# A change to a kernel

A Trainium2 kernel in Tile. Each change is traced through the code before it is run; then its result is given, and at the end why.

## The inputs

From the reference program:

~~~python
D_MODEL = 1024
BATCH = 1
SEQ = 1024
DEPTH = 1
CHUNK = 64
LEFT_CHUNKS = 8
BAND = (LEFT_CHUNKS + 1) * CHUNK
ATT_HEADS = 8
ATT_HEAD_DIM = 64
ATT_WIDTH = ATT_HEADS * ATT_HEAD_DIM
MAX_REL_DIST = 128
SGU_CHUNK = 128
SGU_GROUPS = 4
SGU_WIDTH = 512
SGU_GROUP_DIM = SGU_WIDTH // SGU_GROUPS
N_BRANCHES = 2
IN_WIDTH = 3 * ATT_WIDTH + 2 * SGU_WIDTH + N_BRANCHES * D_MODEL
D_FF = -(-(8 * D_MODEL) // (3 * 256)) * 256
EPS = 1e-6
kernel_name = "hybrid_chunk_attn_sgu_block"
_first_inputs = setup_inputs
_narrow_inputs = setup_inputs
~~~

The reference program's inputs, by name, type and shape:

~~~text
x: float32 [1, 1024, 1024]
norm_mix: float32 [1, 1024]
w_in: float32 [1, 1024, 4608]
att_rel_bias: float32 [1, 8, 257]
sgu_norm_gain: float32 [1, 512]
sgu_norm_bias: float32 [1, 512]
sgu_w: float32 [1, 4, 128, 128]
sgu_b: float32 [1, 4, 128]
w_br_att: float32 [1, 512, 1024]
w_br_sgu: float32 [1, 512, 1024]
b_gate: float32 [1, 2, 1024]
w_out: float32 [1, 1024, 1024]
norm_ffn: float32 [1, 1024]
w_ffn_in: float32 [1, 1024, 5632]
w_ffn_out: float32 [1, 2816, 1024]
norm_final: float32 [1024]
~~~

## The kernel

This version passes the check below. Parts that the changes do not touch are left out, as marked.

~~~python
from contextlib import ExitStack
import numpy as np
import concourse.bass as bass
import concourse.tile as tile
from concourse import mybir
from concourse._compat import with_exitstack
from concourse.masks import make_identity
F32 = mybir.dt.float32
F32R = mybir.dt.float32r
AF = mybir.ActivationFunctionType
OP = mybir.AluOpType
P = 128
D = 1024
S = 1024
KB = D // P
HALF = 512
NT = S // P
HEADS = 8
DH = 64
PAIRS = HEADS // 2
BANDT = 5
GROUPS = 4
DFF = 2816
FB = DFF // P
PARTS = 3
LAST = FB - 6 * PARTS
EPS = 1e-6
NEG = -1e30
GELU_A = 0.044715
GELU_C = 0.7978845608028654
@with_exitstack
def encoder_block(ctx: ExitStack, tc: tile.TileContext, xT, w_in, w_v, w_vs, w_att, w_sgu, w_out,
                  w_ffn_in, w_ffn_out, rel, sgu_wT, sgu_rows, sgu_b, vecs, out):
    nc = tc.nc
    PSUM = bass.MemoryType.PSUM
    const = ctx.enter_context(tc.tile_pool(name="const", bufs=1))
    slots = ctx.enter_context(tc.tile_pool(name="slots", bufs=36))
    wpool = ctx.enter_context(tc.tile_pool(name="wpool", bufs=2))
    tmps = ctx.enter_context(tc.tile_pool(name="tmps", bufs=5))
    small = ctx.enter_context(tc.tile_pool(name="small", bufs=4))
    dram = ctx.enter_context(tc.tile_pool(name="dram", bufs=1, space=bass.MemoryType.DRAM))
    mixer = ctx.enter_context(ExitStack())
    more = mixer.enter_context(tc.tile_pool(name="more", bufs=3))
    ps_d = ctx.enter_context(tc.tile_pool(name="ps_d", bufs=3, space=PSUM))
    banks = ctx.enter_context(ExitStack())
    ps_w = banks.enter_context(tc.tile_pool(name="ps_w", bufs=1, space=PSUM))
    ctx.enter_context(tc.manual_schedule())
    def slot(name, shape=(P, S), dt=F32, pool=slots):
        return pool.tile(list(shape), dt, name=name, tag="slot")
    def tmp(name, shape=(P, HALF), dt=F32):
        return tmps.tile(list(shape), dt, name=name, tag="tmp")
    psum = {"wide": ps_w, "dense": [ps_d], "n": 0}
    def dense_ps(name):
        pools = psum["dense"]
        psum["n"] += 1
        return pools[psum["n"] % len(pools)].tile([P, HALF], F32, name=name, tag="dense")
    def wide_ps(name, tag, shape=(P, S)):
        if psum["wide"] is None:
            return dense_ps(name)
        return psum["wide"].tile(list(shape), F32, name=name, tag=tag)
    units = []
    def block(name, src, cols, keep=None):
        units.append(dict(name=name, src=src, cols=cols, keep=keep))
        return units[-1]
    state = {"dma": 0, "split": 0}
    def two_slots(name, pool=slots):
        return [slot(f"{name}_{part}", dt=F32R, pool=pool) for part in ("hi", "lo")]
    def hi_lo_slot(name):
        t = slot(name, (P, 2, HALF), F32R)
        return t[:, 0], t[:, 1]
    def weight_parts(name, pool=wpool):
        return [pool.tile([P, D], F32R, name=f"{name}_{part}", tag=part) for part in ("hi", "lo")]
    def dma_to(n):
        while state["dma"] < min(n, len(units)):
            u = units[state["dma"]]
            u["raw"] = wpool.tile([P, u["cols"]], F32, name=u["name"] + "_raw", tag="raw")
            nc.sync.dma_start(u["raw"], u["src"])
            state["dma"] += 1
    def split_to(n):
        while state["split"] < min(n, len(units)):
            u = units[state["split"]]
            dma_to(state["split"] + 1)
            u["hi"], u["lo"] = (u["keep"] or weight_parts)(u["name"])
            u["hi"], u["lo"] = u["hi"][:, :u["cols"]], u["lo"][:, :u["cols"]]
            nc.scalar.copy(u["hi"], u["raw"])
            nc.gpsimd.tensor_tensor(out=u["lo"], in0=u["raw"], in1=u["hi"].bitcast(F32), op=OP.subtract)
            state["split"] += 1
    def begin(u):
        n = units.index(u)
        split_to(n + 1)
        dma_to(n + 3)
        split_to(n + 2)
    def split(dst, src, lo_engine=None):
        hi, lo = dst
        nc.scalar.copy(hi, src)
        (lo_engine or nc.gpsimd).tensor_tensor(out=lo, in0=src, in1=hi.bitcast(F32), op=OP.subtract)
    def passes(u, k, rhs):
        hi, lo = rhs
        wh, wl = u["hi"][:, k * P:(k + 1) * P], u["lo"][:, k * P:(k + 1) * P]
        return ((wh, hi), (wh, lo), (wl, hi))
    def half_unit(u, rhs, s, ps):
        kc = len(rhs)
        for k in range(kc):
            for i, (w, x) in enumerate(passes(u, k, rhs[k])):
                nc.tensor.matmul(ps, w, x[:, s], start=k == 0 and i == 0, stop=k == kc - 1 and i == 2)
                yield
    pending = []
    def late_ops(keep, n=None):
        while len(pending) > keep and n != 0:
            if next(pending[0], 0) == 0:
                pending.pop(0)
            elif n is not None:
                n -= 1
    def dense(u, rhs, evac):
        begin(u)
        for half in range(2):
            ps = dense_ps(f"{u['name']}_{half}")
            s = slice(half * HALF, (half + 1) * HALF)
            late_ops(1)
            yield from half_unit(u, rhs, s, ps)
            ops = evac(half, s, ps)
            if ops is not None:
                pending.append(ops)
    def drain(*gens):
        for g in gens:
            for _ in g:
                pass
    qw, kw, uw = {}, {}, {}
    for j in range(PAIRS):
        qw[j] = block(f"wq{j}", w_in[j], D)
        kw[j] = block(f"wk{j}", w_in[4 + j], D)
        if j == 0:
            vw = [block(f"wv{i}", w_v[i], D, keep=two_slots) for i in range(4)]
    for g in range(GROUPS):
        uw[g] = block(f"wu{g}", w_in[8 + g], D)
    gw = {}
    bw = {}
    for b, wb in enumerate((w_att, w_sgu)):
        for j in range(KB):
            gw[b, j] = block(f"wg{b}_{j}", w_in[12 + 8 * b + j], D)
            bw[b, j] = block(f"wb{b}_{j}", wb[j], HALF)
            if b == 0 and j == 1:
                vsw = [block(f"wvs{i}", w_vs[i], D, keep=lambda n, i=i: two_slots(n, late if i < 3 else more)) for i in range(4)]
    ow = [[block(f"wo{half}_{j}", w_out[j], D) for j in range(KB)] for half in range(2)]
    vec = const.tile([P, 40], F32, name="vec")
    nc.scalar.dma_start(vec, vecs)
    g_mix, g_ffn, g_fin, b_gate = vec[:, 0:8], vec[:, 8:16], vec[:, 16:24], vec[:, 24:40]
    ident = const.tile([P, P], F32, name="ident")
    make_identity(nc, ident)
    ones = const.tile([P, 1], F32, name="ones")
    nc.gpsimd.memset(ones, 1.0)
    minus_half = const.tile([P, NT], F32, name="minus_half")
    nc.gpsimd.memset(minus_half, -0.5)
    def inverse_rms(name, ss, n):
        a = small.tile([P, n], F32, name=name + "_a", tag="rms_a")
        y = small.tile([P, n], F32, name=name + "_y", tag="rms_y")
        t = small.tile([P, n], F32, name=name + "_t", tag="rms_t")
        nc.vector.tensor_scalar(a, ss, 1.0 / D, EPS, op0=OP.mult, op1=OP.add)
        return newton(y, a, t)
    def newton(y, a, t):
        nc.gpsimd.tensor_tensor(out=y, in0=a, in1=minus_half[:, :a.shape[1]], op=OP.pow)
        nc.vector.scalar_tensor_tensor(t, y, -0.5, y, op0=OP.mult, op1=OP.mult)
        nc.vector.tensor_tensor(out=t, in0=t, in1=a, op=OP.mult)
        nc.vector.scalar_tensor_tensor(y, t, 1.5, y, op0=OP.add, op1=OP.mult)
        return y
    def sum_features(name, acc, n, tag="v"):
        ps = wide_ps(name, tag, (P, HALF if tag == "v" else S))
        for i in range(n):
            nc.tensor.matmul(ps[:, i:i + 1], acc[:, i * P:(i + 1) * P], ones, start=True, stop=True)
        return ps[:, :n]
    def spread(cols, ps, n):
        for i in range(n):
            nc.tensor.transpose(ps[:, i * P:(i + 1) * P], cols[:, i:i + 1].to_broadcast([P, P]), ident)
    xg = []
    acc = slot("acc")
    def load_x(k):
        xk = slot(f"x{k}")
        nc.sync.dma_start(xk, xT[k * P:(k + 1) * P, :])
        hi, lo = slot(f"xh{k}", dt=F32R), slot(f"xl{k}", dt=F32R)
        xg.append((hi, lo))
        nc.scalar.activation(hi, xk, AF.Copy, scale=g_mix[:, k:k + 1])
        return xk
    def square_x(k, xk):
        hi, lo = xg[k]
        nc.vector.scalar_tensor_tensor(lo, xk, g_mix[:, k:k + 1], hi.bitcast(F32), op0=OP.mult, op1=OP.subtract)
        q = acc if k == 0 else slot(f"xq{k}")
        nc.scalar.activation(q, xk, AF.Square)
        if k:
            nc.vector.tensor_tensor(out=acc, in0=acc, in1=q, op=OP.add)
    def load_first(u, c0, c1):
        s = slice(c0, c1)
        if c0 == 0:
            for part in ("raw", "hi", "lo"):
                u[part] = wpool.tile([P, D], F32 if part == "raw" else F32R, name=u["name"] + part, tag=part)
        nc.sync.dma_start(u["raw"][:, s], u["src"][:, s])
        nc.scalar.copy(u["hi"][:, s], u["raw"][:, s])
        nc.gpsimd.tensor_tensor(out=u["lo"][:, s], in0=u["raw"][:, s], in1=u["hi"][:, s].bitcast(F32), op=OP.subtract)
    warm = small.tile([P, 1], F32, name="warm", tag="warm", bufs=1)
    nc.scalar.activation(warm, ones, AF.Square)
# ... lines 200 to 208 left out
    for k in range(2, KB):
        square_x(k, load_x(k))
        if k >= 6:
            split_to(k - 3)
    dma_to(6)
    split_to(6)
    first = [dense_ps("q0a"), dense_ps("q0b"), dense_ps("k0a"), wide_ps("k0b", "v", (P, HALF))]
    for k in range(KB):
        for i, u in enumerate((qw[0], kw[0])):
            for n, (w, x) in enumerate(passes(u, k, xg[k])):
                for half in range(2):
                    nc.tensor.matmul(first[2 * i + half], w, x[:, half * HALF:(half + 1) * HALF],
                                     start=k == 0 and n == 0, stop=k == KB - 1 and n == 2)
    ss = sum_features("ss1", acc, NT, "t")
    def project(ps, pieces, t):
        for k in range(KB):
            u, i = pieces[k // 2], k % 2
            wh, wl = (u[part][:, i * HALF:(i + 1) * HALF] for part in ("hi", "lo"))
            hi, lo = (x[:, t * P:(t + 1) * P] for x in xg[k])
            for n, (a, b) in enumerate(((hi, wh), (hi, wl), (lo, wh))):
                nc.tensor.matmul(ps, a, b, start=k == 0 and n == 0, stop=k == KB - 1 and n == 2)
                yield
    dma_to(6)
    split_to(6)
    v = [(slot(f"vh{i}", (P, 2, HALF), F32R), slot(f"vl{i}", (P, 2, HALF), F32R)) for i in range(NT // 2)]
    rstd = slot("rstd")
    rstd_tok = const.tile([P, NT], F32, name="rstd_tok")
    def head_operands(j):
        return {n: slot(f"{n}{j}", dt=F32R) for n in ("qa", "qb", "ka", "kb", "kl")}
    def q_evac(o):
        def evac(half, s, ps):
            t = tmp("qt")
            nc.vector.scalar_tensor_tensor(t, ps, DH ** -0.5, rstd[:, s], op0=OP.mult, op1=OP.mult)
            yield 1
            nc.scalar.copy(o["qa"][:DH, s], t[:DH])
            yield 1
            nc.scalar.copy(o["qb"][DH:, s], t[DH:])
            yield 1
            nc.gpsimd.tensor_tensor(out=o["qa"][DH:, s], in0=t[:DH], in1=o["qa"][:DH, s].bitcast(F32), op=OP.subtract)
            nc.gpsimd.tensor_tensor(out=o["qb"][:DH, s], in0=t[DH:], in1=o["qb"][DH:, s].bitcast(F32), op=OP.subtract)
        return evac
    def k_evac(o):
        def evac(half, s, ps):
            t = tmp("kt")
            nc.vector.tensor_tensor(out=t, in0=ps, in1=rstd[:, s], op=OP.mult)
            yield 1
            nc.scalar.copy(o["ka"][:DH, s], t[:DH])
            yield 1
            nc.scalar.copy(o["kb"][DH:, s], t[DH:])
            yield 1
            nc.vector.tensor_copy(o["ka"][DH:, s], o["ka"][:DH, s].bitcast(F32))
            yield 1
            nc.vector.tensor_copy(o["kb"][:DH, s], o["kb"][DH:, s].bitcast(F32))
            yield 1
            for n, r in (("ka", slice(0, DH)), ("kb", slice(DH, P))):
                nc.gpsimd.tensor_tensor(out=o["kl"][r, s], in0=t[r], in1=o[n][r, s].bitcast(F32), op=OP.subtract)
        return evac
    nc.vector.tensor_copy(rstd_tok, inverse_rms("rms1", ss, NT))
    qk = {0: head_operands(0)}
    for i in range(NT // 2):
        ps = wide_ps(f"v{i}", "st"[i % 2], (P, 2, HALF))
        for n in range(2):
            drain(project(ps[:, n], vw, 2 * i + n))
            if i == 0 and n == 0:
                ps2 = wide_ps("rstd1", "t")
                spread(rstd_tok, ps2, NT)
                nc.scalar.copy(rstd, ps2)
        if i:
            dma_to(6 + i)
            split_to(5 + i)
        if i == 0:
            for evac, tiles in ((q_evac(qk[0]), first[:2]), (k_evac(qk[0]), first[2:])):
                for half in range(2):
                    drain(evac(half, slice(half * HALF, (half + 1) * HALF), tiles[half]))
        for n in range(2):
            t = 2 * i + n
            hi, lo = (x[:, n] for x in v[i])
            nc.scalar.activation(hi, ps[:, n], AF.Copy, scale=rstd_tok[:, t:t + 1])
            nc.vector.scalar_tensor_tensor(lo, ps[:, n], rstd_tok[:, t:t + 1], hi.bitcast(F32),
                                           op0=OP.mult, op1=OP.subtract)
    att = [slot(f"att{j}", pool=more if j else slots) for j in range(PAIRS)]
    biases = {}
    band = BANDT * P
    def load_bias(h):
        b = apool.tile([P, band], F32, name=f"bias{h}", tag="bias", bufs=4)
        nc.sync.dma_start(b[:, 3 * P:], rel[h])
        nc.gpsimd.tensor_copy(b[:, :3 * P], b[:, 3 * P:3 * P + 1].to_broadcast([P, 3 * P]))
        nc.gpsimd.memset(b[DH:, :64], NEG)
        nc.gpsimd.memset(b[:DH, band - 64:], NEG)
        biases[h] = b
    steps = [(2 * j + n, (t + 4 * n) % NT) for j in range(PAIRS) for t in range(NT) for n in range(2)]
    live = {}
    def scores(i):
        h, t = steps[i]
        nb = min(t + 1, BANDT)
        w = nb * P
        k0 = (t + 1) * P - w
        o = qk[h // 2]
        q, k, r = ((o["qa"], o["ka"], slice(0, DH)), (o["qb"], o["kb"], slice(DH, P)))[h % 2]
        parts = 2 if nb == BANDT else 1
        c = w // parts
        ps = wide_ps(f"s{i}", "s", (P, 2, HALF))
        qs = slice(t * P, (t + 1) * P)
        for a in range(parts):
            ks = slice(k0 + a * c, k0 + (a + 1) * c)
            nc.tensor.matmul(ps[:, a, :c], q[:, qs], k[:, ks], start=True, stop=False)
            nc.tensor.matmul(ps[:, a, :c], q[r, qs], o["kl"][r, ks], start=False, stop=True)
        p = apool.tile([P, band], F32, name=f"p{i}", tag="p")
        low, tot, inv = (small.tile([P, 1], F32, name=f"{n}{i}", tag=n) for n in ("low", "tot", "inv"))
        bias = biases[h][:, band - w:]
        nc.vector.tensor_tensor_reduce(
            out=p[:, :w].rearrange("p (a c) -> p a c", a=parts), in0=ps[:, :parts, :c],
            in1=bias.rearrange("p (a c) -> p a c", a=parts), scale=-1.0, scalar=3e38,
            op0=OP.add, op1=OP.min, accum_out=low)
        live[i] = dict(p=p[:, :w], low=low, tot=tot, inv=inv, nb=nb)
    def exponents(i):
        e = live[i]
        nc.scalar.activation(e["p"], e["p"], AF.Exp, bias=e["low"], scale=-1.0, accum_out=e["tot"])
        nc.vector.reciprocal(e["inv"], e["tot"])
        nc.vector.tensor_scalar(e["p"], e["p"], e["inv"], None, op0=OP.mult)
    def turn(i):
        e = live[i]
        ps = wide_ps(f"t{i}", "t")
        for b in range(e["nb"]):
            nc.tensor.transpose(ps[:, b * P:(b + 1) * P], e["p"][:, b * P:(b + 1) * P], ident)
        w = e["nb"] * P
        hi, lo = (apool.tile([P, band], F32R, name=f"pt{n}{i}", tag=f"pt{n}") for n in "hl")
        nc.scalar.copy(hi[:, :w], ps[:, :w])
        nc.vector.tensor_tensor(out=lo[:, :w], in0=ps[:, :w], in1=hi[:, :w].bitcast(F32), op=OP.subtract)
        e["pt"] = (hi, lo)
    def values(i):
        h, t = steps[i]
        e = live.pop(i)
        hi, lo = e["pt"]
        ps = wide_ps(f"o{i}", "v", (P, HALF))[:DH, :P]
        nb = e["nb"]
        for b in range(nb):
            kt = t - nb + 1 + b
            vh, vl = (x[:, kt % 2, h * DH:(h + 1) * DH] for x in v[kt // 2])
            bs = slice(b * P, (b + 1) * P)
            for n, (x, y) in enumerate(((vh, hi), (vh, lo), (vl, hi))):
                nc.tensor.matmul(ps, x, y[:, bs], start=b == 0 and n == 0, stop=b == nb - 1 and n == 2)
        r = slice((h % 2) * DH, (h % 2) * DH + DH)
        nc.vector.tensor_copy(att[h // 2][r, t * P:(t + 1) * P], ps)
    def project_pair(j):
        qk[j] = head_operands(j)
        yield from dense(qw[j], xg, q_evac(qk[j]))
        yield from dense(kw[j], xg, k_evac(qk[j]))
    def gelu_ops(x):
        a = tmp("gelu")
        def cubic():
            nc.scalar.activation(a, x, AF.Square)
            yield 1
            nc.vector.tensor_scalar(a, a, GELU_A, 1.0, op0=OP.mult, op1=OP.add)
            yield 1
            nc.gpsimd.tensor_tensor(out=a, in0=a, in1=x, op=OP.mult)
            yield 1
        def rest(dst):
            nc.scalar.activation(a, a, AF.Tanh, scale=GELU_C)
            yield 1
            nc.vector.scalar_tensor_tensor(dst, a, 1.0, x, op0=OP.add, op1=OP.mult)
            yield 1
        return cubic, rest
    gu = []
    def project_u(g):
        gu.append(slot(f"gu{g}"))
        def evac(half, s, ps):
            x = tmp("ux")
            nc.vector.tensor_tensor(out=x, in0=ps, in1=rstd[:, s], op=OP.mult)
            yield 1
            cubic, rest = gelu_ops(x)
            yield from cubic()
            yield from rest(gu[g][:, s])
        yield from dense(uw[g], xg, evac)
    def take(gen, n):
        for _ in range(n):
            if next(gen, 0) == 0:
                return
    with tc.tile_pool(name="apool", bufs=2) as apool:
        load_bias(0)
        load_bias(1)
        filler = iter(())
        for i in range(len(steps) + 2):
            if i % (2 * NT) == 0 and i < len(steps):
                drain(filler)
                late_ops(0)
                j = i // (2 * NT) + 1
                filler = project_pair(j) if j < PAIRS else (x for g in range(GROUPS) for x in project_u(g))
            share = 8 if i < 2 or i >= len(steps) else 3 if j < PAIRS else 5
            if i < len(steps):
                if i % NT == 4 and j < PAIRS:
                    load_bias(2 * j + i // NT % 2)
                scores(i)
            take(filler, share)
            late_ops(0, 1)
            if 1 <= i <= len(steps):
                turn(i - 1)
            if i < len(steps):
                exponents(i)
            take(filler, share)
            late_ops(0, 1 if j < PAIRS else 2)
            if i >= 2:
                values(i - 2)
        drain(filler)
        late_ops(0)
    late = mixer.enter_context(tc.tile_pool(name="late", bufs=6))
    vh = []
    rows = slot("rows", (P, 2, HALF))
    nc.sync.dma_start(rows, sgu_rows.partition_broadcast(P))
    mix = slot("mix", (P, 2, GROUPS, P), pool=more)
    nc.sync.dma_start(mix[:, 0], sgu_wT)
    nc.sync.dma_start(mix[:, 1], sgu_b.partition_broadcast(P))
    for g in range(GROUPS):
        nc.gpsimd.affine_select(out=mix[:, 0, g], in_=mix[:, 0, g], pattern=[[1, P]], compare_op=OP.is_ge,
                                fill=0.0, base=0, channel_multiplier=-1)
    def gate_values():
        split_to(units.index(vsw[-1]) + 1)
        vh.extend(slot(f"vs{i}", (P, 2, HALF)) for i in range(NT // 2))
        agg = small.tile([P, NT, 2], F32, name="agg", tag="agg", bufs=1)
        scale = small.tile([P, NT], F32, name="lnr", tag="lnr", bufs=1)
        rest = {}
        def gelu_end(t):
            y = vh[t // 2][:, t % 2]
            drain(rest.pop(t)(y))
            stats = small.tile([P, 6], F32, name=f"stats{t}", tag="stats")
            nc.vector.bn_stats(stats, y)
            nc.vector.bn_aggr(agg[:, t], stats)
        def deviations(t0, n):
            a, s = (small.tile([P, n], F32, name=f"ln{x}{t0}", tag=f"ln{x}") for x in "as")
            r = scale[:, t0:t0 + n]
            nc.vector.tensor_scalar(a, agg[:, t0:t0 + n, 1], 0.25, EPS, op0=OP.mult, op1=OP.add)
            newton(r, a, s)
            nc.vector.tensor_scalar(r, r, 0.5, None, op0=OP.mult)
        def normalize(t):
            y = vh[t // 2][:, t % 2]
            nc.vector.scalar_tensor_tensor(y, y, agg[:, t, 0:1], rows[:, 0], op0=OP.subtract, op1=OP.mult)
            nc.vector.scalar_tensor_tensor(y, y, scale[:, t:t + 1], rows[:, 1], op0=OP.mult, op1=OP.add)
        for t in range(NT):
            ps = dense_ps(f"vs{t}")
            drain(project(ps, vsw, t))
            x = tmp("vsx")
            nc.scalar.activation(x, ps, AF.Copy, scale=rstd_tok[:, t:t + 1])
            cubic, rest[t] = gelu_ops(x)
            drain(cubic())
            if t:
                gelu_end(t - 1)
            if t == 4:
                deviations(0, 4)
            if t > 4:
                normalize(t - 5)
                after = units.index(vsw[-1]) + 1
                dma_to(after + t - 4)
                split_to(after + t - 5)
        normalize(3)
        yield 1
        gelu_end(NT - 1)
        yield 1
        deviations(4, 4)
        yield 1
        for t in range(4, NT):
            normalize(t)
            yield 1
    sgu = []
    def mix_positions(g):
        pair = two_slots(f"sgu{g}", late if g < 3 else more)
        sgu.append(pair)
        mp = wide_ps(f"mix{g}", "st"[g % 2], (P, NT, P))
        for t in range(NT):
            nc.tensor.matmul(mp[:, t], vh[t // 2][:, t % 2, g * P:(g + 1) * P], mix[:, 0, g], start=True, stop=True)
        for half in range(2):
            s = slice(half * HALF, (half + 1) * HALF)
            m = tmp("mixed")
            nc.vector.tensor_tensor(out=m.rearrange("p (n t) -> p n t", n=4), in0=mp[:, 4 * half:4 * half + 4],
                                    in1=mix[:, 1, g][:, None, :].to_broadcast([P, 4, P]), op=OP.add)
            nc.vector.scalar_tensor_tensor(m, m, 0.5, gu[g][:, s], op0=OP.mult, op1=OP.mult)
            split([d[:, s] for d in pair], m)
    attT = []
    for j in range(PAIRS):
        attT.append(two_slots(f"attT{j}"))
        split(attT[j], att[j], nc.vector)
    m0, merged = [], ([], [])
    def gate_evac(b, j, gate):
        def evac(half, s, ps):
            gate[half] = tmp("gate")
            nc.vector.tensor_tensor(out=gate[half], in0=ps, in1=rstd[:, s], op=OP.mult)
            nc.scalar.activation(gate[half], gate[half], AF.Sigmoid, bias=b_gate[:, 8 * b + j:8 * b + j + 1])
        return evac
    def branch_evac(b, j, gate):
        def evac(half, s, ps):
            if b:
                merged[half].append(hi_lo_slot(f"merged{half}_{j}"))
            elif half == 0:
                m0.append(slot(f"m0_{j}"))
            if b == 0:
                nc.vector.tensor_tensor(out=m0[j][:, s], in0=ps, in1=gate[half], op=OP.mult)
                return
            last = j == KB - 1
            if last and half:
                split_to(units.index(ow[0][1]) + 1)
            m = tmp("merged")
            nc.vector.tensor_tensor(out=m, in0=ps, in1=gate[half], op=OP.mult)
            (nc.vector if last else nc.gpsimd).tensor_tensor(out=m, in0=m, in1=m0[j][:, s], op=OP.add)
            split(merged[half][j], m, nc.vector)
        return evac
    ending = iter(())
    for b, rhs in enumerate((attT, sgu)):
        for j in range(KB):
            gate = {}
            for n, _ in enumerate(dense(gw[b, j], xg, gate_evac(b, j, gate))):
                if n % 6 == 5:
                    next(ending, 0)
            drain(dense(bw[b, j], rhs, branch_evac(b, j, gate)))
            if b == 0 and j == 1:
                ending = gate_values()
                next(ending)
            if b == 0 and 2 <= j < 2 + GROUPS:
                mix_positions(j - 2)
    mixer.close()
    banks.close()
    ps_f = ctx.enter_context(tc.tile_pool(name="ps_f", bufs=5, space=PSUM))
    psum.update(wide=None, dense=[ps_d] * 3 + [ps_f] * 5, n=-1)
    ffn = ctx.enter_context(ExitStack())
    fpool = ffn.enter_context(tc.tile_pool(name="fpool", bufs=2))
    def ftmp(name):
        return fpool.tile([P, HALF], F32, name=name, tag="ftmp", bufs=6)
    h = []
    h_dram = dram.tile([KB, P, S], F32, name="h_dram")
    act_dram = dram.tile([FB, P, S], F32, name="act_dram")
    halves = (slice(0, HALF), slice(HALF, S))
    def add_squares(acc, x, first, engine):
        if first:
            nc.scalar.activation(acc, x, AF.Square)
            return
        q = tmp("sq")[:, :x.shape[1]]
        nc.scalar.activation(q, x, AF.Square)
        engine.tensor_tensor(out=acc, in0=acc, in1=q, op=OP.add)
    def residual(j):
        if j < KB:
            h.append(slot(f"h{j}"))
            nc.sync.dma_start(h[j], xT[j * P:(j + 1) * P, :])
    def operand(name):
        return [[slot(f"{name}{part}{i}", (P, 2, HALF), F32R) for i in range(2)] for part in "hl"]
    def put(name, k, src, lo_engine):
        split([x[k // 2][:, k % 2] for x in right[name]], src, lo_engine)
    right = {}
    exact = [slot(f"exact{i}", (P, 2, HALF)) for i in range(KB // 2)]
    def normed(k, s, bc, dst):
        nc.vector.scalar_tensor_tensor(dst, h[k][:, s], g_ffn[:, k:k + 1], bc, op0=OP.mult, op1=OP.mult)
    AHEAD = 4
    order = [("1", 0)] + [x for f in range(1, AHEAD) for x in (("1", f), ("2", f - 1))] + [("2", AHEAD - 1)]
    for f in range(FB):
        order += [("5", f)] * (f == 0 or f >= AHEAD) + [("6", f), ("3", f), ("7", f)]
        if f + 1 < AHEAD:
            order += [("5", f + 1), ("4", f)]
# ... lines 563 to 566 left out
    moving = {"1": "b11", "2": "b21", "3": "b22", "4": "t4", "5": "t1", "6": "t2", "7": "t3"}
    raws, sums, parts, state_f = {}, {}, {}, {"next": 0}
    def load_raw(f, i):
        name = f"f{'gu'[i]}{f}"
        pool = (fpool, wpool)[i if f < 2 else 1 - f % 2]
        t = slot(name) if 2 <= f < AHEAD else pool.tile([P, D], F32, name=name, tag="raw")
        nc.sync.dma_start(t, w_ffn_in[i * FB + f])
        raws.setdefault(f, []).append(t)
    def load_pair(f):
        if f < FB:
            load_raw(f, 0)
            load_raw(f, 1)
    def combine(name, op, x, y):
        t = fpool.tile([P, HALF], F32, name=name, tag="sum", bufs=3)
        nc.vector.tensor_tensor(out=t, in0=x, in1=y, op=op)
        return t
    def prepare_to(n):
        while state_f["next"] < min(n, len(order)):
            i = state_f["next"]
            p, f = order[i]
            if i % 2 == 0:
# ... lines 588 to 597 left out
            else:
                src = {"1": g0, "2": g1, "4": u1}[p]
            c = slice(i % 2 * HALF, (i % 2 + 1) * HALF)
            split([x[:, c] for x in parts[i // 2]], src)
            if (p, f) == ("7", 1):
                load_pair(5)
            if p == "4" and (f == 1 or f > 3):
                load_pair(4 if f == 1 else f + 2)
            state_f["next"] += 1
    acc = [ftmp("acc0"), ftmp("acc1")]
    residual(0)
    stream = [(half, j) for half in range(2) for j in range(KB)]
    begin(ow[0][0])
    for n, (half, j) in enumerate(stream):
        s = halves[half]
        if half == 0:
            residual(j + 1)
        ps = dense_ps(f"wo{half}_{j}")
        drain(half_unit(ow[half][j], merged[half], halves[0], ps))
        if n + 1 < len(stream):
            begin(ow[stream[n + 1][0]][stream[n + 1][1]])
        if n == KB + 3:
# ... lines 620 to 637 left out
        if half == 1:
            nc.sync.dma_start(h_dram[j], h[j])
            for k in ((), (0,), (1, 2), (3, 4), (5, 6), (7,), (), ())[j]:
# ... lines 641 to 643 left out
                blk = exact[k // 2][:, k % 2]
                normed(k, halves[0], bc, blk)
                put(name, k % 4, blk, nc.vector)
    live = {}
    def product(i):
# ... lines 649 to 655 left out
        for k in range(4):
            hi, lo = (x[k // 2][:, k % 2] for x in right[moving[p]])
            ws = slice(k * P, (k + 1) * P)
            for n, (w, x) in enumerate(((wh, hi), (wh, lo), (wl, hi))):
                nc.tensor.matmul(e[name], w[:, ws], x, start=first and k == 0 and n == 0,
                                 stop=k == 3 and n == 2, skip_group_check=True)
        if i % 2:
            del parts[i // 2]
    def store_act(f, half, x):
        nc.sync.dma_start(act_dram[f][:, halves[half]], x)
    def collect(i):
        p, f = order[i]
        e = live[f]
        if p == "1":
            if f < 2:
                e["sg"] = [ftmp(f"p1_{f}"), ftmp(f"g0_{f}")]
            else:
                t = slot(f"sg{f}", (P, 2, HALF))
                e["sg"] = [t[:, 0], t[:, 1]]
            nc.scalar.copy(e["sg"][0], e["c1"])
        elif p == "2":
            nc.scalar.activation(e["sg"][1], e["c1"], AF.Silu)
        elif p == "5":
            e["p15"] = ftmp(f"p15_{f}")
            nc.scalar.copy(e["p15"], e["c3"])
            nc.gpsimd.tensor_tensor(out=e["p15"], in0=e["p15"], in1=e["sg"][0], op=OP.add)
        elif p == "6":
            e["g"] = tmp(f"g{f}")
# ... lines 684 to 687 left out
        elif p == "7":
            u = tmp(f"u1_{f}")
            nc.vector.tensor_tensor(out=u, in0=e["c2"], in1=e["p15"], op=OP.add)
            nc.vector.tensor_tensor(out=u, in0=u, in1=e["g"], op=OP.mult)
            store_act(f, 1, u)
        else:
            u = tmp(f"u0_{f}")
            nc.vector.tensor_tensor(out=u, in0=e["c2"], in1=e["sg"][0], op=OP.add)
            nc.vector.tensor_tensor(out=u, in0=u, in1=e["sg"][1], op=OP.mult)
            store_act(f, 0, u)
            del live[f]
    b12, t12, b22 = [], [], []
    def at(tiles, k):
        return tiles[k // 2][:, k % 2]
    def fill(tiles, name):
        tiles.extend(slot(f"{name}{i}", (P, 2, HALF)) for i in range(2))
    def put_low(low):
        engine, lo, src, hi = low.pop(0)
        engine.tensor_tensor(out=lo, in0=src, in1=hi, op=OP.subtract)
    def other_operands(bc):
        low = []
        def put_later(name, k, src):
            hi, lo = (x[k // 2][:, k % 2] for x in right[name])
            nc.scalar.copy(hi, src)
            low.append((nc.vector if k % 2 else nc.gpsimd, lo, src, hi.bitcast(F32)))
            if len(low) > 1:
                put_low(low)
        fill(b12, "b12")
        fill(t12, "t12")
        right["t1"] = operand("t1")
        for k in range(4):
            normed(k, halves[1], bc, at(b12, k))
            nc.vector.tensor_tensor(out=at(t12, k), in0=at(b12, k), in1=at(exact, k), op=OP.subtract)
            put_later("t1", k, at(t12, k))
            yield 1
        fill(b22, "b22f")
        right["t2"] = operand("t2")
        for k in range(4):
            normed(4 + k, halves[1], bc, at(b22, k))
            nc.vector.tensor_tensor(out=at(t12, k), in0=at(b22, k), in1=at(t12, k), op=OP.subtract)
            put_later("t2", k, at(t12, k))
# ... lines 729 to 733 left out
        for name, tiles, x, y in (("t3", b12, b22, b12), ("t4", exact[2:], exact[2:], t12)):
# ... lines 735 to 740 left out
    others = iter(())
    last_pair = order.index(("4", FB - 2))
    for i in range(last_pair - 5):
        prepare_to(i + 4)
# ... lines 745 to 750 left out
        if i == 1:
            bc = dense_ps("bc2_1")
            spread(cols, bc, 4)
            others = other_operands(bc)
        take(others, (0, 2, 1, 2, 1, 2, 2, 2, 2, 3, 2, 2)[i] if i < 12 else 2)
    order_g = [(0, 0, "1")] + [x for r in range(1, 4) for x in ((0, r, "1"), (0, r - 1, "2"))] + [(0, 3, "2")]
    order_g += [(c, r, p) for c in range(PARTS) for r in range(4) for p in ("1652734" if c else "65734")]
    fo = [block(f"fo{j}", w_ffn_out[j][:, PARTS * 6 * P:], LAST * P, keep=hi_lo_slot) for j in range(KB)]
    staged, right_g, act = {}, {}, {}
    W3 = 3 * P
    def stage_act(f):
        staged[f] = slot(f"stage{f}")
        nc.sync.dma_start(staged[f], act_dram[f])
    def operands_g(c):
        low = []
        one, two = ([staged.pop(6 * c + 3 * i + k) for k in range(3)] for i in range(2))
        x = {n: [t[:, halves[h]] for t in ts] for n, ts, h in
             (("b11", one, 0), ("b12", one, 1), ("b21", two, 0), ("b22", two, 1))}
        x.update(t1=x["b11"], t2=x["b11"], t3=x["b12"], t4=x["b21"])
        sums = dict(t1=("b12", "b11"), t2=("b22", "t1"), t3=("b22", "b12"), t4=("b21", "t2"))
        n = 0
        for name in ("b11", "t1", "t2", "b21", "t3", "b22", "t4") if c else ("b11", "b21", "t1", "t2", "t3", "b22", "t4"):
            right_g[c, name] = []
            for k in range(3):
# ... lines 775 to 778 left out
                hi, lo = hi_lo_slot(f"{name}_{c}_{k}")
                right_g[c, name].append((hi, lo))
                nc.scalar.copy(hi, src)
                low.append((nc.vector if n % 3 == 2 else nc.gpsimd, lo, src, hi.bitcast(F32)))
                n += 1
                if len(low) > 1:
                    put_low(low)
                yield 1
        put_low(low)
    rows_g, parts_g, sums_g, state_g = {}, {}, {}, {"next": 0}
    def load_rows(n):
        c, r = n // 4, n % 4
        if c < PARTS:
            rows_g[c, r] = []
            for j in (2 * r, 2 * r + 1):
                t = slot(f"fo{c}_{j}") if r % 2 or n == 2 else wpool.tile([P, D], F32, name=f"fo{c}_{j}", tag="raw")
                nc.sync.dma_start(t[:, :2 * W3], w_ffn_out[j][:, c * 2 * W3:(c + 1) * 2 * W3])
                rows_g[c, r].append(t)
    def prepare_g(n):
        while state_g["next"] < min(n, len(order_g)):
            i = state_g["next"]
            c, r, p = order_g[i]
            s_g = sums_g.setdefault(r, {})
            (a11, a12), (a21, a22) = ((t[:, :W3], t[:, W3:2 * W3]) for t in rows_g[c, r])
            def combine(name, op, x, y):
                t = tmp(f"{name}_{i}")[:, :W3]
                nc.vector.tensor_tensor(out=t, in0=x, in1=y, op=op)
                return t
# ... lines 807 to 813 left out
            else:
                src = {"1": a11, "2": a12, "4": a22, "5": s_g.get("s1")}[p]
            t = wpool.tile([P, D], F32R, name=f"g{i}", tag=("hi", "lo")[i % 2])
            parts_g[i] = t[:, :W3], t[:, HALF:HALF + W3]
            split(parts_g[i], src)
            if p == "4":
                load_rows(4 * c + r + 2 if c else {0: 4, 3: 5}.get(r, 4 * PARTS))
            state_g["next"] += 1
    moving_g = {"1": "b11", "2": "b21", "3": "b22", "4": "t4", "5": "t1", "6": "t2", "7": "t3"}
    banks_g = {}
    def product_g(i):
        c, r, p = order_g[i]
        name, first = {"1": ("c1", True), "2": ("c1", False), "5": ("c3", True), "3": ("c3", False),
                       "6": ("c2", True), "7": ("c2", False), "4": ("c2", False)}[p]
        if first:
            banks_g[name, r] = dense_ps(f"{name}_{c}_{r}")
        wh, wl = parts_g.pop(i)
        for k, (hi, lo) in enumerate(right_g[c, moving_g[p]]):
            ws = slice(k * P, (k + 1) * P)
            for n, (w, x) in enumerate(((wh, hi), (wh, lo), (wl, hi))):
                nc.tensor.matmul(banks_g[name, r], w[:, ws], x, start=first and k == 0 and n == 0,
                                 stop=k == 2 and n == 2, skip_group_check=True)
# ... lines 836 to 840 left out
        name, row, half = {"1": ("c1", None, None), "2": ("c1", 0, 0), "5": ("c3", 1, 1), "3": ("c3", 0, 1),
                           "6": ("c2", 0, 1), "7": ("c2", 1, 1), "4": ("c2", 1, 0)}[p]
# ... lines 843 to 848 left out
    def split_act(f):
        act[f] = two_slots(f"act{f}")
        split(act[f], staged.pop(f), nc.vector)
# ... lines 852 to 864 left out
        take(coming, 2 if order[i] in (("5", FB - 1), ("6", FB - 1), ("3", FB - 1)) else 1)
# ... lines 866 to 873 left out
    gpool = ctx.enter_context(tc.tile_pool(name="gpool", bufs=1))
    h_all = gpool.tile([P, KB, S], F32, name="h_all", tag="h")
    h = [h_all[:, j] for j in range(KB)]
    first_g = gpool.tile([P, 4, HALF], F32, name="first_g", tag="first")
# ... lines 878 to 893 left out
        take(coming, 2 if i in (1, 3, 5, 6, 7, 8, 9, 10, 18, 22) else 1)
# ... lines 895 to 905 left out
        ps = wide_ps(f"ss3_{i}", "v")
# ... lines 907 to 912 left out
        ps = dense_ps(f"bc3_{i}")[:, :b - a]
        spread(cols, ps, n)
        rstd = tmp(f"rstd3_{i}")[:, :b - a]
# ... lines 916 to 945 left out
def _blocks(w):
    k, n = w.shape[0] // P, w.shape[1] // P
    return np.ascontiguousarray(w.reshape(k, P, n, P).transpose(2, 1, 0, 3).reshape(n, P, k * P))
def _pieces(w):
    return np.ascontiguousarray(w.reshape(4, 2, P, HALF).transpose(0, 2, 1, 3).reshape(4, P, 2 * HALF))
def kernel(**inputs):
# ... lines 952 to 954 left out
    w_in = a["w_in"][0]
# ... lines 956 to 975 left out
    aps = {n[3:]: nc.dram_tensor(n, v.shape, mybir.dt.from_np(v.dtype), kind="ExternalInput").ap()
           for n, v in arrays.items()}
    out = nc.dram_tensor("out", (D, S), F32, kind="ExternalOutput").ap()
# ... lines 979 to 983 left out
~~~

## The check

Each version is built for the chip and then run in the instruction-level simulator with its race detector on. The run must end, and the outputs must be finite and agree with the reference within bounds. A version can fail by a data race, a semaphore race, a deadlock, NaN or inf, wrong values, a read of memory that it has not written, or a refusal by the build. The simulator fills memory that was never written with NaN and refuses most reads of bytes that still belong to an earlier tile. Tile gives a tile its slot at its first write; tiles of one tag take their slots in the order in which the code first writes them, while other ready work may be reordered; a deadlock over slots is found when the kernel is built.

## Change 1, to the kernel above

~~~diff
--- before.py
+++ after.py
@@ -1,4 +1,5 @@
 from contextlib import ExitStack
+from itertools import chain
 import numpy as np
 import concourse.bass as bass
 import concourse.tile as tile
@@ -24,6 +25,7 @@
 FB = DFF // P
 PARTS = 3
 LAST = FB - 6 * PARTS
+SHARES = (((5, 4), (5, 4)), ((5, 4), (5, 4)), ((3, 3), (3, 3)), ((5, 4), (5, 4)))
 EPS = 1e-6
 NEG = -1e30
 GELU_A = 0.044715
@@ -40,7 +42,7 @@
     small = ctx.enter_context(tc.tile_pool(name="small", bufs=4))
     dram = ctx.enter_context(tc.tile_pool(name="dram", bufs=1, space=bass.MemoryType.DRAM))
     mixer = ctx.enter_context(ExitStack())
-    more = mixer.enter_context(tc.tile_pool(name="more", bufs=3))
+    more = mixer.enter_context(tc.tile_pool(name="more", bufs=4))
     ps_d = ctx.enter_context(tc.tile_pool(name="ps_d", bufs=3, space=PSUM))
     banks = ctx.enter_context(ExitStack())
     ps_w = banks.enter_context(tc.tile_pool(name="ps_w", bufs=1, space=PSUM))
@@ -49,6 +51,7 @@
         return pool.tile(list(shape), dt, name=name, tag="slot")
     def tmp(name, shape=(P, HALF), dt=F32):
         return tmps.tile(list(shape), dt, name=name, tag="tmp")
+    halves = (slice(0, HALF), slice(HALF, S))
     psum = {"wide": ps_w, "dense": [ps_d], "n": 0}
     def dense_ps(name):
         pools = psum["dense"]
@@ -131,8 +134,8 @@
         kw[j] = block(f"wk{j}", w_in[4 + j], D)
         if j == 0:
             vw = [block(f"wv{i}", w_v[i], D, keep=two_slots) for i in range(4)]
-    for g in range(GROUPS):
-        uw[g] = block(f"wu{g}", w_in[8 + g], D)
+        for g in {1: (0,), 2: (1,), 3: (2, 3)}.get(j, ()):
+            uw[g] = block(f"wu{g}", w_in[8 + g], D)
     gw = {}
     bw = {}
     for b, wb in enumerate((w_att, w_sgu)):
@@ -140,7 +143,7 @@
             gw[b, j] = block(f"wg{b}_{j}", w_in[12 + 8 * b + j], D)
             bw[b, j] = block(f"wb{b}_{j}", wb[j], HALF)
             if b == 0 and j == 1:
-                vsw = [block(f"wvs{i}", w_vs[i], D, keep=lambda n, i=i: two_slots(n, late if i < 3 else more)) for i in range(4)]
+                vsw = [block(f"wvs{i}", w_vs[i], D, keep=lambda n, i=i: two_slots(n, late if i < 3 else slots)) for i in range(4)]
     ow = [[block(f"wo{half}_{j}", w_out[j], D) for j in range(KB)] for half in range(2)]
     vec = const.tile([P, 40], F32, name="vec")
     nc.scalar.dma_start(vec, vecs)
@@ -286,7 +289,7 @@
             nc.scalar.activation(hi, ps[:, n], AF.Copy, scale=rstd_tok[:, t:t + 1])
             nc.vector.scalar_tensor_tensor(lo, ps[:, n], rstd_tok[:, t:t + 1], hi.bitcast(F32),
                                            op0=OP.mult, op1=OP.subtract)
-    att = [slot(f"att{j}", pool=more if j else slots) for j in range(PAIRS)]
+    att = []
     biases = {}
     band = BANDT * P
     def load_bias(h):
@@ -371,7 +374,7 @@
         return cubic, rest
     gu = []
     def project_u(g):
-        gu.append(slot(f"gu{g}"))
+        gu.append(slot(f"gu{g}", pool=more if g < 2 else slots))
         def evac(half, s, ps):
             x = tmp("ux")
             nc.vector.tensor_tensor(out=x, in0=ps, in1=rstd[:, s], op=OP.mult)
@@ -380,6 +383,11 @@
             yield from cubic()
             yield from rest(gu[g][:, s])
         yield from dense(uw[g], xg, evac)
+    early = []
+    def early_gate(half, s, ps):
+        if not early:
+            early.append(slot("early"))
+        nc.vector.tensor_tensor(out=early[0][:, s], in0=ps, in1=rstd[:, s], op=OP.mult)
     def take(gen, n):
         for _ in range(n):
             if next(gen, 0) == 0:
@@ -392,21 +400,23 @@
             if i % (2 * NT) == 0 and i < len(steps):
                 drain(filler)
                 late_ops(0)
-                j = i // (2 * NT) + 1
-                filler = project_pair(j) if j < PAIRS else (x for g in range(GROUPS) for x in project_u(g))
-            share = 8 if i < 2 or i >= len(steps) else 3 if j < PAIRS else 5
+                j = i // (2 * NT)
+                att.append(slot(f"att{j}", pool=more if j in (1, 2) else slots))
+                filler = chain(*((project_pair(1), project_u(0)), (project_pair(2), project_u(1)), (project_pair(3),),
+                                 (project_u(2), project_u(3), dense(gw[0, 0], xg, early_gate)))[j])
+            share = SHARES[j][i % 2]
             if i < len(steps):
-                if i % NT == 4 and j < PAIRS:
-                    load_bias(2 * j + i // NT % 2)
+                if i % NT == 4 and j + 1 < PAIRS:
+                    load_bias(2 * j + 2 + i // NT % 2)
                 scores(i)
-            take(filler, share)
+            take(filler, share[0])
             late_ops(0, 1)
             if 1 <= i <= len(steps):
                 turn(i - 1)
             if i < len(steps):
                 exponents(i)
-            take(filler, share)
-            late_ops(0, 1 if j < PAIRS else 2)
+            take(filler, share[1])
+            late_ops(0, 1 + (j == PAIRS - 1))
             if i >= 2:
                 values(i - 2)
         drain(filler)
@@ -418,10 +428,10 @@
     mix = slot("mix", (P, 2, GROUPS, P), pool=more)
     nc.sync.dma_start(mix[:, 0], sgu_wT)
     nc.sync.dma_start(mix[:, 1], sgu_b.partition_broadcast(P))
-    for g in range(GROUPS):
-        nc.gpsimd.affine_select(out=mix[:, 0, g], in_=mix[:, 0, g], pattern=[[1, P]], compare_op=OP.is_ge,
-                                fill=0.0, base=0, channel_multiplier=-1)
     def gate_values():
+        for g in range(GROUPS):
+            nc.gpsimd.affine_select(out=mix[:, 0, g], in_=mix[:, 0, g], pattern=[[1, P]], compare_op=OP.is_ge,
+                                    fill=0.0, base=0, channel_multiplier=-1)
         split_to(units.index(vsw[-1]) + 1)
         vh.extend(slot(f"vs{i}", (P, 2, HALF)) for i in range(NT // 2))
         agg = small.tile([P, NT, 2], F32, name="agg", tag="agg", bufs=1)
@@ -514,15 +524,24 @@
     for b, rhs in enumerate((attT, sgu)):
         for j in range(KB):
             gate = {}
-            for n, _ in enumerate(dense(gw[b, j], xg, gate_evac(b, j, gate))):
-                if n % 6 == 5:
+            if b or j:
+                for n, _ in enumerate(dense(gw[b, j], xg, gate_evac(b, j, gate))):
+                    if (b, j) == (0, 1) and n % 12 == 11:
+                        split_to(units.index(vsw[n // 12]) + 1)
+                    if n % 9 == 8:
+                        next(ending, 0)
+            else:
+                for half, s in enumerate(halves):
+                    gate[half] = early[0][:, s]
+                    nc.scalar.activation(gate[half], gate[half], AF.Sigmoid, bias=b_gate[:, :1])
+            for n, _ in enumerate(dense(bw[b, j], rhs, branch_evac(b, j, gate))):
+                if n % 9 == 8:
                     next(ending, 0)
-            drain(dense(bw[b, j], rhs, branch_evac(b, j, gate)))
             if b == 0 and j == 1:
                 ending = gate_values()
                 next(ending)
-            if b == 0 and 2 <= j < 2 + GROUPS:
-                mix_positions(j - 2)
+            if b == 0 and 3 <= j < 3 + GROUPS:
+                mix_positions(j - 3)
     mixer.close()
     banks.close()
     ps_f = ctx.enter_context(tc.tile_pool(name="ps_f", bufs=5, space=PSUM))
@@ -534,7 +553,6 @@
     h = []
     h_dram = dram.tile([KB, P, S], F32, name="h_dram")
     act_dram = dram.tile([FB, P, S], F32, name="act_dram")
-    halves = (slice(0, HALF), slice(HALF, S))
     def add_squares(acc, x, first, engine):
         if first:
             nc.scalar.activation(acc, x, AF.Square)
~~~

### Trace

**Step 1. The hunks in order.**
- `chain` is imported; `SHARES` adds eight pairs of filler counts.
- Pool `more` goes from 3 to 4 slots of 4096 B.
- `halves` is defined earlier.
- The `wu` units are interleaved after `wk1`, `wk2`, `wk3`.
- `vsw[3]` hi and lo move from `more` to `slots`.
- `att` is filled inside the loop: att0 and att3 in `slots`, att1 and att2 in `more`.
- gu0 and gu1 go to `more`; gu2 and gu3 stay in `slots`.
- `early_gate` writes a new `slots` tile `early`.
- The attention loop is renumbered so `j` is the current pair, with new fillers.
- `affine_select` on `mix` moves into `gate_values`.
- The gate of (0,0) comes from `early`; the `vsw` splits are spread over gate (0,1); `ending` advances every 9 yields, also in branches; `mix_positions` runs after j = 3..6 instead of 2..5.

**Step 2. Space.** Does one more slot fit? The attention phase holds slots 36×4096 = 147456, wpool 6×4096 = 24576, tmps 5×2048 = 10240, more 4×4096 = 16384, and apool 4×2560 + 6×2560 = 25600. That is 224256 B. `const` and `small` add roughly 2 KiB, giving about 226300. The Trainium skill gives 224 KiB = 229376 active per partition, with 16 KiB of that going to a carveout for software-generated descriptors; the printed DMAs issue from sync and scalar only. The printed last phase of the passing kernel already totals 147456+24576+10240+40960 = 223232 plus the same small pools, above 208 KiB, so the full 16 KiB is evidently not taken off here. The attention phase is now 1 KiB above that last phase and about 3 KB under 229376. Some risk stays, but no refusal is shown.

**Step 3. Unit order.** Indices are wq1 6, wk1 7, wu0 8, wq2 9, wk2 10, wu1 11, wq3 12, wk3 13, wu2 14, wu3 15, gw00 16, bw00 17, gw01 18, bw01 19, vsw 20..23. Fillers run pair 1 and u0; pair 2 and u1; pair 3; u2, u3 and gw00: the same order. `begin(gw01)` performs `dma_to(21)` and `split_to(20)`, so bw01 has its parts before the `vsw` splits. Gate (0,1) yields 2·8·3 = 48 times; n = 11, 23, 35, 47 split vsw[0..3]. `late` is already open by then. The later `split_to` in `gate_values` finds nothing left to do, and every split precedes its readers.

**Step 4. Attention indices.** i = 0, 16, 32, 48 append att0..3. At i = 16 and 17, `values(14)` and `values(15)` use `att[h // 2]`, which is att[0], present. att1's first `values(16)` comes at i = 18. Biases: i = 4 loads head 2, i = 12 head 3; i = 36 and 44 load 6 and 7; pair 3 loads none. Pair 0 yields 144 filler items against 16·9 = 144 taken, and `drain(filler)` with `late_ops(0)` finishes any remainder before the next pair's scores. These indices agree.

**Step 5. The early gate.** Is `early` complete before its reader? `early_gate` has no yield, so `evac` emits its vector write at once and returns None. Both halves are written before `drain(filler)` ends. The sigmoid uses `b_gate[:, :1]`, the column 8·0+0 of the old form. The operands are a PSUM input with an SBUF input on VectorE, then SBUF to SBUF on ScalarE: legal. It is closed at the latest by `drain(filler)` after the loop.

**Step 6. Pool `more`.** It receives gu0, att1, gu1, att2, and then `mix` as a fifth tile. The mix DMA waits for att1 or att2, released by `split(attT[j], att[j], nc.vector)` later in the code. That DMA sits on the sync queue; the splits run on ScalarE and VectorE and need no later sync DMA. The `affine_select` that would have held GpSimd is moved past them. So att1 is freed and mix proceeds. At j = 6 the sgu3 pair joins mix after gu0 and gu1 are gone: 3 of 4. There is no cycle here.

**Step 7. `slots` up to `gate_values`.** Pairs 0 to 2: xg 16, v 8, rstd 1, att0 1, two operand sets 10 = 36. Pair 3: 25 + att0 + att3 + 5 + gu2 + gu3 + early = 35. After attention, v and the operands go. When `gate_values` writes vh: xg 16, rstd 1, gu2 and gu3 2, rows 1, attT 8, m0_0 and m0_1 2, vsw3 2, vh 4 = 36. That is exactly full, and it fits.

**Step 8. `slots` through branch 0.** Does the delay of `mix_positions` cost a slot? After the first `next(ending)` vsw3 is free. In j = 2, `ending` gets 5 steps in the gate (n = 8, 17, 26, 35, 44) and 2 in the branch (8, 17): gelu_end, deviations, normalize 4..7, end. So rows is freed in j = 2, and vh is complete before `mix_positions(0)`.

Fixed holders now: xg 16, read by every gate; rstd 1, read by every gate; attT 8, read by every `bw` of b = 0; vh 4, read until `mix_positions(3)` after j = 6. That is 29, plus gu2 and gu3 = 31.
- j = 2: m0_0..m0_2, 34.
- j = 3: 35; then `mix_positions(0)` frees gu0, which sits in `more`.
- j = 4: 36; then `mix_positions(1)` frees gu1, also in `more`.
- j = 5: `m0.append(slot(f"m0_{j}"))` and the write of m0_5 need a 37th.

The old code at j = 5 had gu0..gu2 already freed from `slots`: 29 + gu3 + 6 = 36. The constant 36 was met exactly there, which supports the counting.

**Step 9. Can the 37th be freed?** m0_5's first write is `nc.vector.tensor_tensor(out=m0[j][:, s], in0=ps, in1=gate[half], op=OP.mult)`. The next release in `slots` is gu2, whose last reader is `nc.vector.scalar_tensor_tensor(m, m, 0.5, gu[g][:, s], ...)` in `mix_positions(2)`, emitted after branch (0,5). Both are on VectorE, and the Trainium skill calls that queue strict FIFO. Unlike the mix DMA of step 6, the blocked write stands in front of its releaser on the same engine. The other holders cannot help: xg, rstd and attT have readers in j = 6 and 7, vh in g = 2 and 3, gu3 in `mix_positions(3)`, and m0_0..m0_4 are read only for b = 1.

One escape remains: the build could move the vector work of `mix_positions(2)` ahead of the m0_5 write. Its inputs would be ready, since vh, mix and gu2 exist, the `late` slots are free and tmps has room. But the kernel runs under `tc.manual_schedule()`, which points to written order per engine. At j = 6 the shortage repeats: 29 + gu3 + 7 = 37, again with the releaser behind the write.

**Step 10. Remaining places.** `late` takes six vsw tiles, then sgu0..2 after the projections end: 6. The dense PSUM pool keeps 3 banks and the wide tags 2+2+1, 8 in all. Wrong values are not suggested by any renumbering. The omitted lines of `prepare_to`, `product` and the feed-forward part are not touched except by the earlier `halves`, whose value is unchanged.

**Step 11. Weighing.** The one fault followed to an end is the slot shortage at m0_5: 37 live tiles for 36 slots, with the release behind the blocked VectorE write. It would be found as a cycle over slots when the kernel is built, before any simulated value. Lesser doubts are reordering that rescues it, and the tight SBUF total. The forecast is a deadlock.

Verdict before the run: it deadlocks (chance of passing: 13 in 100).

### Result

The version deadlocked.

~~~text
DeadlockException: Deadlock detected!
Tile m0_5_4536 (needed by I-4537, InstTensorTensor from kernel.py::513) is waiting for a slot of tag 'slot' of pool 'slots' (bufs=36); all of that tag's slots are held by attT0_hi_3618, attT0_lo_3619, attT1_hi_3622, attT1_lo_3623, attT2_hi_3626, attT2_lo_3627, attT3_hi_3630, attT3_lo_3631, gu2_2828, gu3_3057, m0_0_3655, m0_1_3768, m0_2_4203, m0_3_4300, m0_4_4418, rstd_326, vs0_3788, vs1_3789, vs2_3790, vs3_3791, xh0_99, xh1_118, xh2_133, xh3_142, xh4_151, xh5_160, xh6_169, xh7_184, xl0_100, xl1_119, xl2_134, xl3_143, xl4_152, xl5_161, xl6_170, xl7_185.
Tile wb0_7_raw_4635 (needed by I-4636, InstDMACopy from kernel.py::80) is waiting for a slot of tag 'raw' of pool 'wpool' (bufs=2); all of that tag's slots are held by wb0_6_raw_4517, wg0_7_raw_4573.
Tile wg0_6_1_4607 (needed by I-4608, InstMatmult from kernel.py::108) is waiting for a slot of tag 'dense' of pool 'ps_d' (bufs=3); all of that tag's slots are held by wb0_5_0_4523, wb0_5_1_4538, wg0_6_0_4579.
If the tiles on a line above must be live at the same time, raise bufs= for their tag or give some of them another tag.
  line 997, in kernel: with tile.TileContext(nc) as tc:
~~~

## Trying a fix

Steps 8 and 9 found this fault: `m0_5` waits while attT 8, xg 16, `rstd`, `vs0..3`, `gu2`, `gu3` and `m0_0..m0_4` hold all 36 slots. The `wb0_7_raw` and `wg0_6_1` lines follow from it. The repair must home one tile elsewhere; `more` has one slot spare.

~~~diff
--- before.py
+++ after.py
@@ -509,5 +509,5 @@
                 merged[half].append(hi_lo_slot(f"merged{half}_{j}"))
             elif half == 0:
-                m0.append(slot(f"m0_{j}"))
+                m0.append(slot(f"m0_{j}", pool=slots if j else more))
             if b == 0:
                 nc.vector.tensor_tensor(out=m0[j][:, s], in0=ps, in1=gate[half], op=OP.mult)
~~~

In `slots`, j = 5 and j = 6 each come to 36, and j = 7 to 32. In `more`, `m0_0` follows the att splits and joins gu0, gu1 and mix: 4. Later mix, `m0_0` and the sgu3 pair make 4 again, gu0 and gu1 being gone. Both pools are exactly full, and space totals are unchanged. The remaining risk is a later fault that this deadlock hid; a pass is likely. Chance of passing: 86 in 100.

The patched version passed the check.

The run confirms that moving `m0_0` to `more` ends the deadlock and that both pools and the space total suffice; the patched version was not run on a chip. The patch cures the fault for the check and gives up no part of the change, only the spare slot of `more`, held until branch (1,0). Homing `m0_1` there instead would give the same counts at j = 5 and j = 6; that was not run. The sentence that the repair must home one tile elsewhere is too strong. Mixing again after j = 2..5 would leave 36 live tiles at j = 4 and at j = 5 by the same count, but it would take back the delay, and it was not run either.

## Why change 1 failed

The deciding rule is that under `tc.manual_schedule()` a full tag cannot serve a write whose next release in that tag is written after it on the same engine; it comes from the message and the code. In the passing kernel all four gu tiles lay in `slots` and mixing began after j = 2, so at j = 5 only `gu3` remained: 29 + 1 + 6 = 36.

On a chip. The build stops while the instructions are being ordered, so no program exists and nothing reaches a chip.

The trace in hindsight. The forecast of a deadlock was right, and steps 8 and 9 decided it.

Step 9's "points to written order per engine" was an inference from `tc.manual_schedule()`; the deadlock shows that no reordering rescued the write. Step 2's inference that the full 16 KiB is not taken off, drawn from the last phase of the passing kernel, held: the patched version has the same pool sizes and passed, so the space total is settled for the check. The repeat at j = 6 named in step 9 was never reached in the failing version; the patched version lacks it, since one m0 tile lies outside `slots`.

To carry over. When a change moves some tiles of a full tag to another pool and delays the loop that frees the rest, recount the live tiles at each trip's first write, crediting each release to its own pool and only if its last reader does not wait for that write, through the order of its engine or through data. A release that is written later on another engine can still serve the write, as the splits that free att1 and att2 serve the `mix` DMA in step 6.
